# A change to a kernel

A Trainium2 kernel in Tile. Each change is traced through the code before it is run; then its result is given, and at the end why.

## The inputs

From the reference program:

~~~python
D_MODEL = 1024
BATCH = 1
SEQ = 1024
DEPTH = 1
SSD_EXPAND = 2
SSD_D_INNER = SSD_EXPAND * D_MODEL
SSD_HEAD_DIM = 64
SSD_N_HEADS = SSD_D_INNER // SSD_HEAD_DIM
SSD_N_GROUPS = 4
SSD_HEADS_PER_GROUP = SSD_N_HEADS // SSD_N_GROUPS
SSD_D_STATE = 128
SSD_CONV_WIDTH = 4
SSD_CHUNK = 128
SSD_CONV_DIM = SSD_D_INNER + 2 * SSD_N_GROUPS * SSD_D_STATE
DT_MIN = 1e-3
DT_MAX = 1e-1
SC_WIDTH = D_MODEL
SC_CONV_WIDTH = 3
N_BRANCHES = 2
D_FF = 2816
FFN_CONV_WIDTH = 3
EPS = 1e-6
IN_SPLIT_SIZES = (SSD_D_INNER, SSD_CONV_DIM, SSD_N_HEADS,
                  SC_WIDTH, SC_WIDTH, SC_WIDTH, N_BRANCHES * D_MODEL)
D_IN_PROJ = sum(IN_SPLIT_SIZES)
kernel_name = "hybrid_ssd_shortconv_adaln_block"
_drawn_inputs = setup_inputs
def setup_inputs(seed: int = 0) -> dict:
    key = jax.random.key(seed)
    ks = jax.random.split(key, 32)
    f32 = jnp.float32
    def dense(k, fan_in, fan_out, scale=1.0):
        return jax.random.normal(k, (DEPTH, fan_in, fan_out), f32) * (scale * fan_in ** -0.5)
    def gain(k, n):
        return 1.0 + 0.05 * jax.random.normal(k, (DEPTH, n), f32)
    def small(k, shape, s=0.02):
        return s * jax.random.normal(k, shape, f32)
    u = jax.random.uniform(ks[8], (DEPTH, SSD_N_HEADS), f32)
    dt0 = jnp.exp(u * (np.log(DT_MAX) - np.log(DT_MIN)) + np.log(DT_MIN))
    dt_bias = dt0 + jnp.log(-jnp.expm1(-dt0))
    a_log = jnp.log(jax.random.uniform(ks[9], (DEPTH, SSD_N_HEADS), f32, 1.0, 16.0))
    return {
        "x": jax.random.normal(ks[0], (BATCH, SEQ, D_MODEL), f32),
        "c": jax.random.normal(ks[1], (BATCH, D_MODEL), f32),
        "ada_w": dense(ks[2], D_MODEL, 6 * D_MODEL, 0.5),
        "ada_b": small(ks[3], (DEPTH, 6 * D_MODEL)),
        "mix_pre_g": gain(ks[4], D_MODEL),
        "mix_post_g": gain(ks[5], D_MODEL),
        "w_in": dense(ks[6], D_MODEL, D_IN_PROJ),
        "ssd_conv_w": jax.random.normal(ks[7], (DEPTH, SSD_CONV_WIDTH, SSD_CONV_DIM), f32) * SSD_CONV_WIDTH ** -0.5,
        "ssd_conv_b": small(ks[10], (DEPTH, SSD_CONV_DIM)),
        "ssd_dt_bias": dt_bias,
        "ssd_a_log": a_log,
        "ssd_d": 1.0 + 0.1 * jax.random.normal(ks[11], (DEPTH, SSD_N_HEADS), f32),
        "ssd_norm_g": gain(ks[12], SSD_D_INNER),
        "w_ssd_out": dense(ks[13], SSD_D_INNER, D_MODEL),
        "sc_conv_w": jax.random.normal(ks[14], (DEPTH, SC_CONV_WIDTH, SC_WIDTH), f32) * SC_CONV_WIDTH ** -0.5,
        "w_sc_out": dense(ks[15], SC_WIDTH, D_MODEL),
        "w_o": dense(ks[16], D_MODEL, D_MODEL),
        "ffn_pre_g": gain(ks[17], D_MODEL),
        "ffn_post_g": gain(ks[18], D_MODEL),
        "w_up": dense(ks[19], D_MODEL, 2 * D_FF),
        "ffn_conv_w": jax.random.normal(ks[20], (DEPTH, FFN_CONV_WIDTH, 2 * D_FF), f32) * FFN_CONV_WIDTH ** -0.5,
        "ffn_conv_b": small(ks[21], (DEPTH, 2 * D_FF)),
        "w_down": dense(ks[22], D_FF, D_MODEL),
    }
def setup_inputs(seed=0):
    import zlib
    import numpy as np
    out = dict(_drawn_inputs(seed))
    spreads = {}
    factors = {'mix_post_g': 3.4,
     'ssd_conv_b': 8.0,
     'ssd_d': 4.643,
     'ssd_norm_g': 6.223,
     'ffn_pre_g': 2.99,
     'ffn_post_g': 3.975,
     'ffn_conv_b': 7.261}
    for name, (base, spread) in spreads.items():
        noise = np.random.default_rng([zlib.crc32(name.encode()), seed]).standard_normal(out[name].shape)
        drawn = base * np.exp(spread * noise) if base else spread * noise
        out[name] = __import__('jax').numpy.asarray(drawn.astype(out[name].dtype))
    for name, factor in factors.items():
        out[name] = (out[name] * factor).astype(out[name].dtype)
    return out
~~~

## The kernel

This version passes the check below.

~~~python
from contextlib import ExitStack
import concourse.bass as bass
import concourse.tile as tile
from concourse import mybir
from concourse.masks import make_identity
from concourse._compat import with_exitstack
F32 = mybir.dt.float32
F32R = mybir.dt.float32r
BF16 = mybir.dt.bfloat16
AF = mybir.ActivationFunctionType
ALU = mybir.AluOpType
P = 128
T = 1024
D = 1024
KT = D // P
NG = 4
NCH = 8
DFF = 2816
KF = DFF // P
EPS = 1e-6
PACK = [
    ("c", 8), ("ada_b", 48), ("mix_pre_g", 8), ("ffn_pre_g", 8),
    ("mix_post_g", 8), ("ffn_post_g", 8), ("norm_g", 16),
    ("ssd_d", 16), ("ssd_w", 96), ("ssd_b", 24), ("sc_w", 24), ("ffn_w", 132),
    ("ffn_b", 44), ("dt_bias", 1), ("a_log", 1),
]
@with_exitstack
def hybrid_kernel(ctx: ExitStack, tc: tile.TileContext, x, pack, ada_w, w_in,
                  w_ssd, w_sc, w_o, w_up, w_down, out):
    nc = tc.nc
    V, S, G, PE, SY = nc.vector, nc.scalar, nc.gpsimd, nc.tensor, nc.sync
    const = ctx.enter_context(tc.tile_pool(name="const", bufs=1))
    rawp = ctx.enter_context(tc.tile_pool(name="rawp", bufs=4))
    ev = ctx.enter_context(tc.tile_pool(name="ev", bufs=4))
    qp = ctx.enter_context(tc.tile_pool(name="qp", bufs=10))
    act = ctx.enter_context(tc.tile_pool(name="act", bufs=36))
    small = ctx.enter_context(tc.tile_pool(name="small", bufs=4))
    dram = ctx.enter_context(tc.tile_pool(name="dram", bufs=1, space=bass.MemoryType.DRAM))
    class Scope:
        def __init__(self):
            self.es = ExitStack()
        def pool(self, name, bufs, **kw):
            return self.es.enter_context(tc.tile_pool(name=name, bufs=bufs, **kw))
        def psum(self, name, bufs):
            return self.pool(name, bufs, space=bass.MemoryType.PSUM)
        def close(self):
            self.es.close()
    cur = {}
    def evt(name):
        return ev.tile([P, T], F32, tag="ev", name=name)
    def qt(name):
        return qp.tile([P, 512], F32, tag="q", name=name)
    def bank(name):
        return cur["sp"].tile([P, 512], F32, tag="sp", name=name)
    npack = sum(n for _, n in PACK)
    pk = const.tile([P, npack], F32, name="pk")
    SY.dma_start(pk, pack)
    cv = {}
    off = 0
    for nm, n in PACK:
        cv[nm] = pk[:, off:off + n]
        off += n
    ident = const.tile([P, P], F32, name="ident")
    make_identity(nc, ident)
    ones = const.tile([P, P], F32, name="ones")
    G.memset(ones, 1.0)
    nhalf = const.tile([P, 1], F32, name="nhalf")
    G.memset(nhalf, -0.5)
    xbc_d = [dram.tile([P, 6, T], F32, name=f"xbc_d{g}") for g in range(NG)]
    z_d = [dram.tile([P, 4, T], F32, name=f"z_d{g}") for g in range(NG)]
    y_d = [dram.tile([P, 4, T], F32, name=f"y_d{g}") for g in range(NG)]
    ysc_d = [dram.tile([P, T], F32, name=f"ysc_d{i}") for i in range(KT)]
    gate_d = [dram.tile([P, T], F32, name=f"gate_d{i}") for i in range(16)]
    f_d = [dram.tile([P, T], F32, name=f"f_d{i}") for i in range(KF)]
    x1_d = [dram.tile([P, D], F32, name=f"x1_d{i}") for i in range(NCH)]
    g_d = [dram.tile([P, D], F32, name=f"g_d{i}") for i in range(2)]
    h2_d = [dram.tile([P, 512], F32, name=f"h2_d{k}") for k in range(KT)]
    a21_d = [dram.tile([P, 512], F32, name=f"a21_d{k}") for k in range(4)]
    acs_d = dram.tile([NCH, 32, P], F32, name="acs_d")
    def rstd_from(ss, n, name):
        m = small.tile([P, 1], F32, tag="ms", name=name + "_m")
        V.tensor_scalar(m, ss, 1.0 / n, EPS, op0=ALU.mult, op1=ALU.add)
        r = small.tile([P, 1], F32, tag="rstd", name=name)
        G.tensor_tensor(r, m, nhalf, op=ALU.pow)
        return r
    def load_raw(src, name):
        raw = rawp.tile([P, T], F32, tag="raw", name=name + "_raw")
        SY.dma_start(raw, src)
        return raw
    def split(src, hi, lo):
        S.copy(hi, src)
        V.tensor_sub(lo, src, hi.bitcast(F32))
    def load_split(src, name):
        raw = load_raw(src, name)
        hi = cur["wp"].tile([P, T], F32R, tag="hi", name=name + "_hi")
        lo = cur["wp"].tile([P, T], F32R, tag="lo", name=name + "_lo")
        split(raw, hi, lo)
        return [(hi[:, k * P:(k + 1) * P], lo[:, k * P:(k + 1) * P]) for k in range(8)]
    def small_split(src, name):
        hi = cur["ws"].tile([P, 512], F32R, tag="whi", name=name + "_hi")
        lo = cur["ws"].tile([P, 512], F32R, tag="wlo", name=name + "_lo")
        split(src, hi, lo)
        return [(hi[:, k * P:(k + 1) * P], lo[:, k * P:(k + 1) * P]) for k in range(4)]
    def gemm_into(ps, A, W):
        n = len(A)
        for k in range(n):
            wh, wl = W[k]
            for th in range(2):
                ah, al = A[k][th]
                PE.matmul(ps[th], wh, ah, start=(k == 0), stop=False)
                PE.matmul(ps[th], wh, al, start=False, stop=False)
            for th in range(2):
                PE.matmul(ps[th], wl, A[k][th][0], start=False, stop=(k == n - 1))
    def gemm(A, W, name):
        ps = cur["pm"].tile([P, 2, 512], F32, tag="mm", name=name)
        gemm_into([ps[:, 0, :], ps[:, 1, :]], A, W)
        return ps.rearrange("p a b -> p (a b)")
    def product(ps, A, W, first):
        for k in range(4):
            wh, wl = W[k]
            ah, al = A[k]
            skip = not first
            PE.matmul(ps, wh, ah, start=(first and k == 0), stop=False, skip_group_check=skip)
            PE.matmul(ps, wh, al, start=False, stop=False, skip_group_check=skip)
            PE.matmul(ps, wl, ah, start=False, stop=(k == 3), skip_group_check=skip)
    def pair(A, src0, src1, name):
        r0 = load_raw(src0, name + "_0")
        r1 = load_raw(src1, name + "_1")
        b11, b21, b12, b22 = r0[:, 0:512], r0[:, 512:T], r1[:, 0:512], r1[:, 512:T]
        w11 = small_split(b11, name + "_b11")
        w21 = small_split(b21, name + "_b21")
        def tt(n):
            return cur["ws"].tile([P, 512], F32, tag="t", name=f"{name}_{n}", bufs=3)
        t1 = tt("t1")
        V.tensor_sub(t1, b12, b11)
        w1 = small_split(t1, name + "_t1")
        t2 = tt("t2")
        V.tensor_sub(t2, b22, t1)
        w2 = small_split(t2, name + "_t2")
        w22 = small_split(b22, name + "_b22")
        t3 = tt("t3")
        V.tensor_sub(t3, b22, b12)
        w3 = small_split(t3, name + "_t3")
        t4 = tt("t4")
        V.tensor_sub(t4, b21, t2)
        w4 = small_split(t4, name + "_t4")
        p1 = bank(name + "_p1")
        p2 = bank(name + "_p2")
        p5 = bank(name + "_p5")
        u0 = evt(name + "_u0")
        u1 = evt(name + "_u1")
        product(p1, A["11"], w11, True)
        q1 = qt(name + "_q1")
        S.copy(q1, p1)
        product(p2, A["12"], w21, True)
        V.tensor_tensor(u0[:, 0:512], p2, q1, op=ALU.add)
        product(p5, A["s1"], w1, True)
        q5 = qt(name + "_q5")
        S.copy(q5, p5)
        product(p1, A["s2"], w2, False)
        q6 = qt(name + "_q6")
        S.copy(q6, p1)
        product(p5, A["s4"], w22, False)
        V.tensor_tensor(u1[:, 0:512], p5, q6, op=ALU.add)
        product(p1, A["s3"], w3, False)
        V.tensor_tensor(u1[:, 512:T], p1, q5, op=ALU.add)
        product(p1, A["22"], w4, False)
        S.copy(u0[:, 512:T], p1)
        return u0, u1
    def new_act(name, pool=None):
        if pool is None:
            return act.tile([P, 512], F32R, tag="act", name=name)
        return pool.tile([P, 512], F32R, tag="sx", name=name)
    def split_act(src, name, pool=None):
        d = (new_act(name + "h", pool), new_act(name + "l", pool))
        split(src, *d)
        return d
    csil = const.tile([P, 8], F32, name="csil")
    S.activation(csil, cv["c"], AF.Silu)
    def ada_chan(i, name):
        acc = [qt(f"{name}_acc{h}") for h in range(2)]
        for k in range(KT):
            pc = load_raw(ada_w[k * P:(k + 1) * P, i * D:(i + 1) * D], f"{name}_p{k}")
            for h in range(2):
                src = pc[:, h * 512:h * 512 + 512]
                if k == 0:
                    V.tensor_scalar(acc[h], src, csil[:, 0:1], None, op0=ALU.mult)
                else:
                    V.scalar_tensor_tensor(acc[h], src, csil[:, k:k + 1], acc[h], op0=ALU.mult, op1=ALU.add)
        ps = cur["ax"].tile([P, 512], F32, tag=cur["axt"], name=name + "_ps")
        for j in range(KT):
            PE.matmul(ps[:, j:j + 1], acc[j // 4][:, (j % 4) * P:(j % 4 + 1) * P], ones[:, 0:1], start=True, stop=True)
        r = const.tile([P, 8], F32, name=name + "_c")
        V.tensor_add(r, ps[:, 0:8], cv["ada_b"][:, i * 8:(i + 1) * 8])
        return r
    def plus_one(r, g):
        V.scalar_tensor_tensor(r, r, 1.0, cv[g], op0=ALU.add, op1=ALU.mult)
        return r
    def ada_gate(i, g, dst, name):
        r = ada_chan(i, name)
        V.tensor_mul(r, r, cv[g])
        for hf in range(2):
            d = qt(f"{name}_d{hf}")
            for j in range(4):
                V.tensor_scalar(d[:, j * P:(j + 1) * P], ident, r[:, hf * 4 + j:hf * 4 + j + 1], None, op0=ALU.mult)
            ps = bank(f"{name}_ps{hf}")
            PE.matmul(ps, ones, d, start=True, stop=True)
            e = qt(f"{name}_e{hf}")
            S.copy(e, ps)
            SY.dma_start(dst[:, hf * 512:hf * 512 + 512], e)
    junk = const.tile([P, D], BF16, name="junk")
    def sumsq(src, name):
        ss = small.tile([P, 1], F32, tag="ss", name=name)
        S.activation(junk, src, AF.Square, accum_out=ss)
        return ss
    def channels(tiles, th, s, b, name):
        for k in range(KT):
            ps = bank(f"{name}_t{th}_{k}")
            for j in range(4):
                PE.transpose(ps[:, j * P:(j + 1) * P], tiles[j][:, k * P:(k + 1) * P], ident)
            t = qt(f"{name}_a{th}_{k}")
            S.activation(t, ps, AF.Identity, scale=s[:, k:k + 1], bias=b[:, k:k + 1])
            yield t
    def build_lower(ts, A, name, plain=None):
        keep = {"21": [], "s1": []}
        for k, t in enumerate(ts):
            if k < 4:
                u = cur["sx"].tile([P, 512], F32, tag="sx", name=f"{name}_k21_{k}")
                G.tensor_copy(u, t)
                keep["21"].append(u)
                if plain is not None:
                    SY.dma_start(a21_d[k], t)
                    plain.append(split_act(t, f"{name}21_{k}", cur["sx"]))
            else:
                A["22"].append(split_act(t, f"{name}22_{k}"))
                u = cur["sx"].tile([P, 512], F32, tag="sx", name=f"{name}_ks1_{k}")
                G.tensor_tensor(u, t, keep["21"][k - 4], op=ALU.add)
                keep["s1"].append(u)
                A["s1"].append(split_act(u, f"{name}s1_{k}"))
        return keep
    def build_upper(ts, A, keep, name):
        for k, t in enumerate(ts):
            if k < 4:
                A["11"].append(split_act(t, f"{name}11_{k}"))
                s2t, s3t = keep["s1"][k], keep["21"][k]
                G.tensor_tensor(s2t, s2t, t, op=ALU.subtract)
                A["s2"].append(split_act(s2t, f"{name}s2_{k}", None if k < 2 else cur["sx"]))
                G.tensor_tensor(s3t, t, s3t, op=ALU.subtract)
                A["s3"].append(split_act(s3t, f"{name}s3_{k}", cur["sx"]))
            else:
                A["12"].append(split_act(t, f"{name}12_{k}"))
                G.tensor_tensor(t, t, keep["s1"][k - 4], op=ALU.subtract)
                A["s4"].append(split_act(t, f"{name}s4_{k}", cur["sx"]))
    def operands():
        return {n: [] for n in ("11", "12", "22", "s1", "s2", "s3", "s4")}
    def pair_scope():
        ph = Scope()
        cur["sx"] = ph.pool("sx", 20)
        cur["ws"] = ph.pool("ws", 7)
        cur["sp"] = ph.psum("b7", 7)
        cur["ax"], cur["axt"] = ph.psum("ax", 1), "ax"
        return ph
    ph = pair_scope()
    tokS = const.tile([P, NCH, 4, 32], F32, name="tokS")
    def load_x(th):
        xs = []
        for j in range(4):
            i = th * 4 + j
            xt = evt(f"x{i}")
            SY.dma_start(xt, x[i * P:(i + 1) * P, :])
            r = rstd_from(sumsq(xt, f"xss{i}"), D, f"xr{i}")
            V.tensor_scalar(xt, xt, r, None, op0=ALU.mult)
            xs.append(xt)
        return xs
    xs = load_x(1)
    s1 = plus_one(ada_chan(1, "sc1"), "mix_pre_g")
    sh1 = ada_chan(0, "sh1")
    A1 = operands()
    a21 = []
    keep = build_lower(channels(xs, 1, s1, sh1, "h"), A1, "h", a21)
    build_upper(channels(load_x(0), 0, s1, sh1, "h"), A1, keep, "h")
    def dt_gemm():
        raw = load_raw(w_in[0], "wdt")
        W = small_split(raw[:, 0:512], "wdt0") + small_split(raw[:, 512:T], "wdt1")
        pss = [bank("dtps0"), bank("dtps1")]
        Ap = [(A1["11"][k], a21[k]) for k in range(4)] + [(A1["12"][k], A1["22"][k]) for k in range(4)]
        gemm_into(pss, Ap, W)
        for th in range(2):
            S.activation(dtv[:, th * 512:th * 512 + 512], pss[th], AF.Identity, bias=cv["dt_bias"])
    def dt_phase():
        nega = const.tile([P, 1], F32, name="nega")
        S.activation(nega, cv["a_log"], AF.Exp)
        V.tensor_scalar(nega, nega, -1.0, None, op0=ALU.mult)
        for th in range(2):
            v = dtv[:, th * 512:th * 512 + 512]
            e = qt(f"dt_e{th}")
            V.scalar_tensor_tensor(e, v, -1.0, v, op0=ALU.mult, op1=ALU.min)
            S.activation(e, e, AF.Exp)
            u = qt(f"dt_u{th}")
            V.tensor_scalar(u, e, 1.0, None, op0=ALU.add)
            l = qt(f"dt_l{th}")
            S.activation(l, u, AF.Ln)
            V.tensor_scalar(v, v, 0.0, None, op0=ALU.max)
            V.tensor_add(v, v, l)
            V.scalar_tensor_tensor(e, u, -1.0, e, op0=ALU.add, op1=ALU.subtract)
            V.reciprocal(u, u)
            V.tensor_mul(e, e, u)
            V.tensor_sub(v, v, e)
            a = qt(f"dt_a{th}")
            V.tensor_scalar(a, v, nega, None, op0=ALU.mult)
            cs = qt(f"dt_cs{th}")
            for c in range(4):
                sl = slice(c * P, (c + 1) * P)
                V.tensor_tensor_scan(cs[:, sl], ones, a[:, sl], 0.0, op0=ALU.mult, op1=ALU.add)
            SY.dma_start(acs_d[th * 4:th * 4 + 4].rearrange("c h l -> h c l"),
                         cs[0:32, :].rearrange("h (c l) -> h c l", c=4))
            st = qt(f"dt_st{th}")
            S.copy(st[0:32, :], cs[0:32, :])
            V.tensor_copy(st[32:64, :], v[32:64, :])
            S.activation(st[64:96, :], cs[64:96, :], AF.Exp)
            for c in range(4):
                sl = slice(c * P, (c + 1) * P)
                S.activation(st[96:128, sl], cs[96:128, sl], AF.Exp, scale=-1.0,
                             bias=cs[96:128, c * P + P - 1:c * P + P])
            ps = bank(f"tokps{th}")
            for j in range(4):
                PE.transpose(ps[:, j * P:(j + 1) * P], st[:, j * P:(j + 1) * P], ident)
            V.tensor_copy(tokS[:, th * 4:th * 4 + 4], ps.rearrange("p (c q h) -> p c q h", c=4, q=4))
    dtv = evt("dtv")
    dt_gemm()
    def xbc_pair(g, j):
        us = pair(A1, w_in[1 + g * 10 + j], w_in[1 + g * 10 + j + 1], f"x{g}_{j}")
        for o in range(2):
            u = us[o]
            t = g * 6 + j + o
            w = cv["ssd_w"][:, t * 4:t * 4 + 4]
            v = evt(f"xv{t}")
            S.activation(v, u, AF.Identity, scale=w[:, 3:4], bias=cv["ssd_b"][:, t:t + 1])
            for k in (2, 1, 0):
                s = 3 - k
                V.scalar_tensor_tensor(v[:, s:], u[:, :T - s], w[:, k:k + 1], v[:, s:], op0=ALU.mult, op1=ALU.add)
            S.activation(v, v, AF.Silu)
            SY.dma_start(xbc_d[g][:, j + o, :], v)
    def z_pair(g, j):
        us = pair(A1, w_in[1 + g * 10 + 6 + j], w_in[1 + g * 10 + 7 + j], f"z{g}_{j}")
        for o in range(2):
            S.activation(us[o], us[o], AF.Silu)
            SY.dma_start(z_d[g][:, j + o, :], us[o])
    for g in range(NG):
        for j in range(0, 6, 2):
            xbc_pair(g, j)
        if g == 0:
            dt_phase()
        for j in range(0, 4, 2):
            z_pair(g, j)
    ph.close()
    wps = Scope()
    cur["wp"] = wps.pool("wp", 2)
    pss = Scope()
    cur["pm"] = pss.psum("pm", 2)
    cur["sp"] = pss.psum("sp", 4)
    cur["ax"], cur["axt"] = cur["sp"], "sp"
    for k in range(4):
        t = qt(f"a21r{k}")
        SY.dma_start(t, a21_d[k])
        a21[k] = split_act(t, f"a21b_{k}")
    A1p = [(A1["11"][k], a21[k]) for k in range(4)] + [(A1["12"][k], A1["22"][k]) for k in range(4)]
    ph = Scope()
    ld = ph.pool("ld", 2)
    sw = ph.pool("sw", 1)
    mask = sw.tile([P, P], F32, name="mask")
    G.memset(mask, 1.0)
    G.affine_select(out=mask, in_=mask, pattern=[[1, P]], base=0, channel_multiplier=-1,
                    compare_op=ALU.is_ge, fill=0.0)
    def bc(ap, n):
        return ap.unsqueeze(2).to_broadcast([P, ap.shape[1], n])
    pend = []
    def ssd_late():
        pn, y2, r, nm, yo, g, c = pend.pop(0)
        rs = sw.tile([P, P], F32, tag="rs", name=f"rs{nm}", bufs=2)
        V.tensor_scalar(rs, ident, r, None, op0=ALU.mult)
        tc.keep_in_program_order(PE.matmul(pn[:, 0:P], ones, rs, start=True, stop=True))
        V.tensor_tensor(y2, y2, pn[:, 0:P].unsqueeze(1).to_broadcast([P, 4, P]), op=ALU.mult)
        if c % 2 == 1:
            SY.dma_start(y_d[g][:, :, (c - 1) * P:(c + 1) * P], yo)
    def ssd_group(g):
        state = None
        xb = zt = yo = None
        for c in range(NCH):
            nm = f"{g}_{c}"
            if c % 2 == 0:
                tsl = slice(c * P, c * P + 256)
                xb = ld.tile([P, 6, 256], F32, tag="xb", name=f"xb{nm}")
                SY.dma_start(xb, xbc_d[g][:, :, tsl])
                zt = ld.tile([P, 4, 256], F32, tag="zt", name=f"zt{nm}")
                SY.dma_start(zt, z_d[g][:, :, tsl])
                yo = ld.tile([P, 4, 256], F32, tag="yo", name=f"yo{nm}")
            cs = slice((c % 2) * P, (c % 2) * P + P)
            hs = slice(g * 8, g * 8 + 8)
            E = ld.tile([P, 8, P], F32, tag="E", name=f"E{nm}")
            SY.dma_start(E.rearrange("p h l -> p (h l)"),
                         acs_d[c, hs, :].rearrange("h l -> (h l)").partition_broadcast(P))
            if c < NCH - 1 and c > 0:
                cd = small.tile([P, 8], F32, tag="cd", name=f"cd{nm}")
                S.activation(cd, E[:, :, P - 1], AF.Exp)
            tS = tokS[:, c]
            ps = bank(f"xT{nm}")
            for i in range(4):
                PE.transpose(ps[:, i * P:(i + 1) * P], xb[:, i, cs], ident)
            xdt = sw.tile([P, 8, 64], F32, tag="xdt", name=f"xdt{nm}", bufs=2)
            V.tensor_tensor(xdt, ps.rearrange("p (h d) -> p h d", h=8), bc(tS[:, 1, hs], 64), op=ALU.mult)
            pb = bank(f"BT{nm}")
            PE.matmul(pb[:, P:2 * P], xb[:, 4, cs], xb[:, 5, cs], start=True, stop=True)
            sm = sw.tile([P, P], F32, tag="sm", name=f"sm{nm}")
            V.tensor_tensor(sm, pb[:, P:2 * P], mask, op=ALU.mult)
            if c < NCH - 1:
                PE.transpose(pb[:, 0:P], xb[:, 4, cs], ident)
                Bt = sw.tile([P, P], F32, tag="Bt", name=f"Bt{nm}")
                S.copy(Bt, pb[:, 0:P])
                xw = sw.tile([P, 8, 64], F32, tag="xw", name=f"xw{nm}")
                G.tensor_tensor(xw, xdt, bc(tS[:, 3, hs], 64), op=ALU.mult)
            for h in range(8):
                V.tensor_scalar(E[:, h, :], E[:, h, :], tS[:, 0, g * 8 + h:g * 8 + h + 1], 0.0,
                                op0=ALU.subtract, op1=ALU.min)
            S.activation(E, E, AF.Exp)
            V.tensor_tensor(E, E, sm.unsqueeze(1).to_broadcast([P, 8, P]), op=ALU.mult)
            pd = bank(f"yd{nm}")
            for h in range(8):
                PE.matmul(pd[:, h * 64:(h + 1) * 64], E[:, h, :], xdt[:, h, :], start=True, stop=True)
            y = sw.tile([P, 512], F32, tag="y", name=f"y{nm}", bufs=2)
            if c > 0:
                po = bank(f"yoff{nm}")
                PE.matmul(po, xb[:, 5, cs], state, start=True, stop=True)
                V.tensor_tensor(y.rearrange("p (h d) -> p h d", h=8), po.rearrange("p (h d) -> p h d", h=8),
                                bc(tS[:, 2, hs], 64), op=ALU.mult)
                V.tensor_tensor(y, pd, y, op=ALU.add)
            else:
                S.copy(y, pd)
            if c < NCH - 1:
                pst = bank(f"st{nm}")
                PE.matmul(pst, Bt, xw.rearrange("p h d -> p (h d)"), start=True, stop=True)
                ns = sw.tile([P, 512], F32, tag="state", name=f"state{nm}", bufs=2)
                if c > 0:
                    G.tensor_tensor(ns.rearrange("p (h d) -> p h d", h=8),
                                    state.rearrange("p (h d) -> p h d", h=8), bc(cd, 64), op=ALU.mult)
                    V.tensor_tensor(ns, pst, ns, op=ALU.add)
                else:
                    S.copy(ns, pst)
                state = ns
            pt = bank(f"yT{nm}")
            for i in range(4):
                ins = PE.transpose(pt[:, i * P:(i + 1) * P], y[:, i * P:(i + 1) * P], ident)
            tc.keep_in_program_order(ins)
            if pend:
                ssd_late()
            y2 = yo[:, :, cs]
            for i in range(4):
                V.scalar_tensor_tensor(yo[:, i, cs], xb[:, i, cs], cv["ssd_d"][:, g * 4 + i:g * 4 + i + 1],
                                       pt[:, i * P:(i + 1) * P], op0=ALU.mult, op1=ALU.add)
            V.tensor_tensor(y2, y2, zt[:, :, cs], op=ALU.mult)
            sq = sw.tile([P, 4, P], F32, tag="sq", name=f"sq{nm}", bufs=2)
            S.activation(sq, y2, AF.Square)
            V.tensor_tensor(sq[:, 0:2, :], sq[:, 0:2, :], sq[:, 2:4, :], op=ALU.add)
            V.tensor_tensor(sq[:, 0, :], sq[:, 0, :], sq[:, 1, :], op=ALU.add)
            pn = bank(f"nrm{nm}")
            PE.matmul(pn[:, P:P + 1], sq[:, 0, :], ones[:, 0:1], start=True, stop=True)
            r = rstd_from(pn[:, P:P + 1], 512, f"yr{nm}")
            pend.append((pn, y2, r, nm, yo, g, c))
    def sc_tile(i):
        W = load_split(w_in[41 + i * 3], f"wsc{i}")
        pc = gemm(A1p, W, f"scc{i}")
        ct = evt(f"sct{i}")
        S.copy(ct, pc)
        W = load_split(w_in[41 + i * 3 + 1], f"wsh{i}")
        ph = gemm(A1p, W, f"sch{i}")
        V.tensor_tensor(ct, ph, ct, op=ALU.mult)
        w = cv["sc_w"][:, i * 3:i * 3 + 3]
        u = evt(f"scu{i}")
        S.activation(u, ct, AF.Copy, scale=w[:, 2:3])
        for k in (1, 0):
            s = 2 - k
            V.scalar_tensor_tensor(u[:, s:], ct[:, :T - s], w[:, k:k + 1], u[:, s:], op0=ALU.mult, op1=ALU.add)
        W = load_split(w_in[41 + i * 3 + 2], f"wsb{i}")
        pb = gemm(A1p, W, f"scb{i}")
        V.tensor_tensor(u, pb, u, op=ALU.mult)
        SY.dma_start(ysc_d[i], u)
    def gate_tile(i):
        W = load_split(w_in[65 + i], f"wg{i}")
        ps = gemm(A1p, W, f"gps{i}")
        u = evt(f"gu{i}")
        S.activation(u, ps, AF.Tanh, scale=0.5)
        SY.dma_start(gate_d[i], u)
    jobs = [(sc_tile, i) for i in range(8)] + [(gate_tile, i) for i in range(16)]
    cuts = [0, 4, 8, 12, 24]
    for g in range(NG):
        ssd_group(g)
        if g == NG - 1:
            ssd_late()
        for fn, i in jobs[cuts[g]:cuts[g + 1]]:
            fn(i)
        if g == 0:
            ada_gate(2, "mix_post_g", g_d[0], "gt1")
        elif g == 1:
            s2 = plus_one(ada_chan(4, "sc2"), "ffn_pre_g")
        elif g == 2:
            sh2 = ada_chan(3, "sh2")
            ada_gate(5, "ffn_post_g", g_d[1], "gt2")
    ph.close()
    cur["pm"] = cur["sp"] = None
    pss.close()
    pss = Scope()
    cur["pm"] = pss.psum("pm3", 3)
    cur["sp"] = pss.psum("sp2", 2)
    ph = Scope()
    b2 = ph.pool("b2", 27)
    gp = ph.pool("gp", 1)
    G1 = gp.tile([P, D], F32, name="G1")
    SY.dma_start(G1, g_d[0])
    def slot(pool, name):
        if pool is act:
            return act.tile([P, 512], F32R, tag="act", name=name)
        return pool.tile([P, 512], F32R, tag="b2", name=name)
    def reload_split(src, g, pool, name):
        t = qt(name + "_r")
        SY.dma_start(t, src)
        d = (slot(pool, name + "h"), slot(pool, name + "l"))
        if g is None:
            split(t, *d)
        else:
            S.activation(d[0], t, AF.Copy, scale=g)
            V.scalar_tensor_tensor(d[1], t, g, d[0].bitcast(F32), op0=ALU.mult, op1=ALU.subtract)
        return d
    def mm3(ps, A, W, k, n):
        (ah, al), (wh, wl) = A, W
        PE.matmul(ps, wh, ah, start=(k == 0), stop=False)
        PE.matmul(ps, wh, al, start=False, stop=False)
        PE.matmul(ps, wl, ah, start=False, stop=(k == n - 1))
    def branches(th):
        tsl = slice(th * 512, th * 512 + 512)
        Ay = [reload_split(y_d[k // 4][:, k % 4, tsl], cv["norm_g"][:, k:k + 1], b2 if k < 13 else act, f"y{th}_{k}")
              for k in range(16)]
        As = [reload_split(ysc_d[k][:, tsl], None, act, f"ys{th}_{k}") for k in range(KT)]
        mix = []
        for i in range(KT):
            gts = []
            for o in range(2):
                gt = qt(f"gt{th}_{i}_{o}")
                SY.dma_start(gt, gate_d[2 * i + o][:, tsl])
                gts.append(gt)
            ps = cur["pm"].tile([P, 2, 512], F32, tag="mm", name=f"bps{th}_{i}")
            for h in range(2):
                W = load_split(w_ssd[h * 8 + i], f"wy{th}_{i}_{h}")
                for k in range(8):
                    mm3(ps[:, 0, :], Ay[h * 8 + k], W[k], h * 8 + k, 16)
            W = load_split(w_sc[i], f"ws{th}_{i}")
            for k in range(8):
                mm3(ps[:, 1, :], As[k], W[k], k, 8)
            for o in range(2):
                V.scalar_tensor_tensor(gts[o], gts[o], 1.0, ps[:, o, :], op0=ALU.add, op1=ALU.mult)
            V.tensor_add(gts[0], gts[0], gts[1])
            pool = act if i < 7 else b2
            d = (slot(pool, f"mix{th}_{i}h"), slot(pool, f"mix{th}_{i}l"))
            S.activation(d[0], gts[0], AF.Copy, scale=0.5)
            V.scalar_tensor_tensor(d[1], gts[0], 0.5, d[0].bitcast(F32), op0=ALU.mult, op1=ALU.subtract)
            mix.append(d)
        return mix
    def out_pair(th, jp, mix):
        xts, pss_ = [], []
        for j in (2 * jp, 2 * jp + 1):
            i = th * 4 + j
            pss_.append(cur["pm"].tile([P, 2, 512], F32, tag="mm", name=f"ops{i}"))
        for k in range(KT):
            raw = load_raw(w_o[k * P:(k + 1) * P, :], f"wo{th}_{jp}_{k}")
            wh = cur["wp"].tile([P, T], F32R, tag="hi", name=f"woh{th}_{jp}_{k}")
            wl = cur["wp"].tile([P, T], F32R, tag="lo", name=f"wol{th}_{jp}_{k}")
            split(raw, wh, wl)
            mh, ml = mix[k]
            for q in range(2):
                js = slice((2 * jp + q) * P, (2 * jp + q + 1) * P)
                ps = pss_[q]
                for oh in range(2):
                    os = slice(oh * 512, oh * 512 + 512)
                    PE.matmul(ps[:, oh, :], mh[:, js], wh[:, os], start=(k == 0), stop=False)
                    PE.matmul(ps[:, oh, :], mh[:, js], wl[:, os], start=False, stop=False)
                for oh in range(2):
                    os = slice(oh * 512, oh * 512 + 512)
                    PE.matmul(ps[:, oh, :], ml[:, js], wh[:, os], start=False, stop=(k == KT - 1))
        res = []
        for q in range(2):
            i = th * 4 + 2 * jp + q
            xt = load_raw(x[i * P:(i + 1) * P, :], f"xr{i}")
            pf = pss_[q].rearrange("p a b -> p (a b)")
            r = rstd_from(sumsq(pf, f"oss{i}"), D, f"or{i}")
            t = evt(f"ot{i}")
            V.scalar_tensor_tensor(t, pf, r, G1, op0=ALU.mult, op1=ALU.mult)
            V.tensor_add(t, t, xt)
            SY.dma_start(x1_d[i], t)
            r2 = rstd_from(sumsq(t, f"o2s{i}"), D, f"o2r{i}")
            V.tensor_scalar(t, t, r2, None, op0=ALU.mult)
            res.append(t)
        return res
    m1 = branches(1)
    xn = out_pair(1, 0, m1) + out_pair(1, 1, m1)
    for k, t in enumerate(channels(xn, 1, s2, sh2, "f")):
        SY.dma_start(h2_d[k], t)
    m0 = branches(0)
    xn = out_pair(0, 0, m0) + out_pair(0, 1, m0)
    ph.close()
    pss.close()
    wps.close()
    ph = pair_scope()
    A2 = operands()
    def lower():
        for k in range(KT):
            t = qt(f"h2r{k}")
            SY.dma_start(t, h2_d[k])
            yield t
    keep = build_lower(lower(), A2, "f")
    build_upper(channels(xn, 0, s2, sh2, "f"), A2, keep, "f")
    for i in range(KF):
        us = pair(A2, w_up[2 * i], w_up[2 * i + 1], f"u{i}")
        vs = []
        for j in range(2):
            t = j * KF + i
            w = cv["ffn_w"][:, t * 3:t * 3 + 3]
            v = evt(f"uv{i}_{j}")
            S.activation(v, us[j], AF.Identity, scale=w[:, 2:3], bias=cv["ffn_b"][:, t:t + 1])
            for k in (1, 0):
                s = 2 - k
                V.scalar_tensor_tensor(v[:, s:], us[j][:, :T - s], w[:, k:k + 1], v[:, s:], op0=ALU.mult, op1=ALU.add)
            if j == 0:
                S.activation(v, v, AF.Silu)
            vs.append(v)
        V.tensor_mul(vs[0], vs[0], vs[1])
        SY.dma_start(f_d[i], vs[0])
    ph.close()
    ph = Scope()
    wd = ph.pool("wd", 5)
    fa = ph.pool("fa", 14)
    gp = ph.pool("gp", 1)
    cur["sp"] = ph.psum("b8", 8)
    G2 = gp.tile([P, D], F32, name="G2")
    SY.dma_start(G2, g_d[1])
    LAST = 5
    def down_mm(pss, op, j, k):
        fh, fl, wh, wl = op
        js = slice(j * P, (j + 1) * P)
        for oh in range(2):
            os = slice(oh * 512, oh * 512 + 512)
            PE.matmul(pss[j][oh], fh[:, js], wh[:, os], start=(k == 0), stop=False)
            PE.matmul(pss[j][oh], fh[:, js], wl[:, os], start=False, stop=False)
        for oh in range(2):
            os = slice(oh * 512, oh * 512 + 512)
            PE.matmul(pss[j][oh], fl[:, js], wh[:, os], start=False, stop=(k == KF - 1))
    for th in range(2):
        pss = [[bank(f"dps{th}_{j}_{oh}") for oh in range(2)] for j in range(4)]
        ops = []
        for k in range(KF):
            raw = qt(f"fr{th}_{k}")
            SY.dma_start(raw, f_d[k][:, th * 512:th * 512 + 512])
            fh = new_act(f"fh{th}_{k}")
            if k % 2:
                fl = fa.tile([P, 512], F32R, tag="fa", name=f"fl{th}_{k}")
            else:
                fl = new_act(f"fl{th}_{k}")
            split(raw, fh, fl)
            wr = load_raw(w_down[k * P:(k + 1) * P, :], f"wd{th}_{k}")
            wh = wd.tile([P, T], F32R, tag="hi", name=f"wd_hi{th}_{k}")
            wl = wd.tile([P, T], F32R, tag="lo", name=f"wd_lo{th}_{k}")
            split(wr, wh, wl)
            ops.append((fh, fl, wh, wl))
            if k < KF - LAST:
                for j in range(4):
                    down_mm(pss, ops[k], j, k)
        for j in range(4):
            i = th * 4 + j
            for k in range(KF - LAST, KF):
                down_mm(pss, ops[k], j, k)
            xt = load_raw(x1_d[i], f"x1r{i}")
            t = evt(f"dt{i}")
            S.copy(t[:, 0:512], pss[j][0])
            V.tensor_copy(t[:, 512:T], pss[j][1])
            r = rstd_from(sumsq(t, f"dss{i}"), D, f"dr{i}")
            V.scalar_tensor_tensor(t, t, r, G2, op0=ALU.mult, op1=ALU.mult)
            V.tensor_add(t, t, xt)
            SY.dma_start(out[0, i * P:(i + 1) * P, :], t)
    ph.close()
def _layout(a):
    import numpy as np
    def g(n):
        return np.asarray(a[n])
    def cm(v):
        return v.reshape(-1, P).T
    xbc0, dt0, b0, c0, h0, g0 = 2048, 5120, 5152, 6176, 7200, 8224
    w = g("w_in")[0]
    cols = []
    for gi in range(NG):
        cols += [xbc0 + gi * 512 + j * P for j in range(4)]
        cols += [xbc0 + 2048 + gi * P, xbc0 + 2560 + gi * P]
        cols += [gi * 512 + j * P for j in range(4)]
    for i in range(8):
        cols += [c0 + i * P, h0 + i * P, b0 + i * P]
    for i in range(8):
        cols += [g0 + i * P, g0 + 1024 + i * P]
    def tiles(m, cs):
        return np.stack([m[:, c:c + P].reshape(-1, P, P).transpose(1, 0, 2).reshape(P, -1) for c in cs])
    wdt = w[:, dt0:dt0 + 32]
    wdt = np.concatenate([wdt] * 4, axis=1)
    w_in = np.concatenate([tiles(wdt, [0]), tiles(w, cols)])
    ws = g("w_ssd_out")[0]
    oc = [i * P for i in range(8)]
    w_ssd = np.concatenate([tiles(ws[:1024], oc), tiles(ws[1024:], oc)])
    w_sc = tiles(g("w_sc_out")[0], oc)
    w_up = tiles(g("w_up")[0], [j * DFF + i * P for i in range(KF) for j in range(2)])
    order = []
    for gi in range(NG):
        order += [gi * 4 + j for j in range(4)] + [16 + gi, 20 + gi]
    def conv(v, order=None):
        k, n = v.shape
        r = v.reshape(k, n // P, P).transpose(2, 1, 0)
        if order is not None:
            r = r[:, order]
        return r.reshape(P, -1)
    parts = {
        "c": cm(g("c")[0]),
        "ada_b": cm(g("ada_b")[0]),
        "mix_pre_g": cm(g("mix_pre_g")[0]),
        "ffn_pre_g": cm(g("ffn_pre_g")[0]),
        "mix_post_g": cm(g("mix_post_g")[0]),
        "ffn_post_g": cm(g("ffn_post_g")[0]),
        "norm_g": cm(g("ssd_norm_g")[0]),
        "ssd_d": cm(np.repeat(g("ssd_d")[0], 64)),
        "ssd_w": conv(g("ssd_conv_w")[0], order),
        "ssd_b": cm(g("ssd_conv_b")[0])[:, order],
        "sc_w": conv(g("sc_conv_w")[0]),
        "ffn_w": conv(g("ffn_conv_w")[0]),
        "ffn_b": cm(g("ffn_conv_b")[0]),
        "dt_bias": np.tile(g("ssd_dt_bias")[0], 4)[:, None],
        "a_log": np.tile(g("ssd_a_log")[0], 4)[:, None],
    }
    for n, k in PACK:
        assert parts[n].shape == (P, k), (n, parts[n].shape)
    pack = np.concatenate([parts[n] for n, _ in PACK], axis=1)
    arrs = [g("x")[0], pack, g("ada_w")[0], w_in, w_ssd, w_sc, g("w_o")[0], w_up, g("w_down")[0]]
    return [np.ascontiguousarray(v) for v in arrs]
_NAMES = ["x", "pack", "ada_w", "w_in", "w_ssd", "w_sc", "w_o", "w_up", "w_down"]
def kernel(**inputs):
    import concourse.bacc as _bacc
    from concourse.bass_utils import run_bass_kernel_spmd as _run
    nc = _bacc.Bacc("TRN2", target_bir_lowering=False, num_devices=1)
    arrays, args = {}, []
    for name, a in zip(_NAMES, _layout(inputs)):
        arrays[f"in_{name}_dram"] = a
        args.append(nc.dram_tensor(f"in_{name}_dram", a.shape, mybir.dt.from_np(a.dtype), kind="ExternalInput").ap())
    args.append(nc.dram_tensor("out_0_dram", (1, T, D), F32, kind="ExternalOutput").ap())
    with tile.TileContext(nc) as tc:
        hybrid_kernel(tc, *args)
    r = _run(nc, [arrays], core_ids=[0])
    return r.results[0]["out_0_dram"]
~~~

## The check

Each version is built for the chip and then run in the instruction-level simulator with its race detector on. The run must end, and the outputs must be finite and agree with the reference within bounds. A version can fail by a data race, a semaphore race, a deadlock, NaN or inf, wrong values, a read of memory that it has not written, or a refusal by the build. The simulator fills memory that was never written with NaN and refuses most reads of bytes that still belong to an earlier tile. Tile gives a tile its slot at its first write; tiles of one tag take their slots in the order in which the code first writes them, while other ready work may be reordered; a deadlock over slots is found when the kernel is built. The race detector takes semaphore waits and drains, with what follows from them, as order. Queue order serves between TensorE's matmuls and transposes, except in the row-tile case below; on another engine it does not order a compute instruction's write after an earlier compute instruction's read, whatever the distance. It also counts as data races, when nothing orders them, two engines on one PSUM bank and 32-partition quadrant, reads included; two matmuls from different row tiles of one tiling mode into one bank and quadrant; and two Pool instructions in which different Q7 cores both read or both write the same 16 partitions, the cores being counted from each operand's start partition. A wait on an engine's compute instruction covers its earlier compute instructions. Most reads of SBUF or PSUM bytes last written under another tensor's name are refused, padding included.

## Change 1, to the kernel above

~~~diff
--- before.py
+++ after.py
@@ -122,7 +122,9 @@
             skip = not first
             PE.matmul(ps, wh, ah, start=(first and k == 0), stop=False, skip_group_check=skip)
             PE.matmul(ps, wh, al, start=False, stop=False, skip_group_check=skip)
-            PE.matmul(ps, wl, ah, start=False, stop=(k == 3), skip_group_check=skip)
+            ins = PE.matmul(ps, wl, ah, start=False, stop=(k == 3), skip_group_check=skip)
+        return ins
+    last = [None]
     def pair(A, src0, src1, name):
         r0 = load_raw(src0, name + "_0")
         r1 = load_raw(src1, name + "_1")
@@ -164,7 +166,7 @@
         V.tensor_tensor(u1[:, 0:512], p5, q6, op=ALU.add)
         product(p1, A["s3"], w3, False)
         V.tensor_tensor(u1[:, 512:T], p1, q5, op=ALU.add)
-        product(p1, A["22"], w4, False)
+        last[0] = product(p1, A["22"], w4, False)
         S.copy(u0[:, 512:T], p1)
         return u0, u1
     def new_act(name, pool=None):
@@ -177,12 +179,17 @@
         return d
     csil = const.tile([P, 8], F32, name="csil")
     S.activation(csil, cv["c"], AF.Silu)
-    def ada_chan(i, name):
+    def ada_chan(i, name, early=False):
         acc = [qt(f"{name}_acc{h}") for h in range(2)]
         for k in range(KT):
-            pc = load_raw(ada_w[k * P:(k + 1) * P, i * D:(i + 1) * D], f"{name}_p{k}")
+            if not early:
+                pc = load_raw(ada_w[k * P:(k + 1) * P, i * D:(i + 1) * D], f"{name}_p{k}")
             for h in range(2):
-                src = pc[:, h * 512:h * 512 + 512]
+                if early:
+                    src = cur["ws"].tile([P, 512], F32, tag="whi", name=f"{name}_p{k}_{h}")
+                    SY.dma_start(src, ada_w[k * P:(k + 1) * P, i * D + h * 512:i * D + h * 512 + 512])
+                else:
+                    src = pc[:, h * 512:h * 512 + 512]
                 if k == 0:
                     V.tensor_scalar(acc[h], src, csil[:, 0:1], None, op0=ALU.mult)
                 else:
@@ -213,28 +220,29 @@
         ss = small.tile([P, 1], F32, tag="ss", name=name)
         S.activation(junk, src, AF.Square, accum_out=ss)
         return ss
-    def channels(tiles, th, s, b, name):
+    def channels(tiles, th, s, b, name, low=False):
         for k in range(KT):
             ps = bank(f"{name}_t{th}_{k}")
             for j in range(4):
                 PE.transpose(ps[:, j * P:(j + 1) * P], tiles[j][:, k * P:(k + 1) * P], ident)
-            t = qt(f"{name}_a{th}_{k}")
+            if th == 1 and k < 4 and low:
+                t = cur["sx"].tile([P, 512], F32, tag="sx", name=f"{name}_k21_{k}")
+            else:
+                t = qt(f"{name}_a{th}_{k}")
             S.activation(t, ps, AF.Identity, scale=s[:, k:k + 1], bias=b[:, k:k + 1])
             yield t
     def build_lower(ts, A, name, plain=None):
         keep = {"21": [], "s1": []}
         for k, t in enumerate(ts):
             if k < 4:
-                u = cur["sx"].tile([P, 512], F32, tag="sx", name=f"{name}_k21_{k}")
-                G.tensor_copy(u, t)
-                keep["21"].append(u)
+                keep["21"].append(t)
                 if plain is not None:
                     SY.dma_start(a21_d[k], t)
                     plain.append(split_act(t, f"{name}21_{k}", cur["sx"]))
             else:
                 A["22"].append(split_act(t, f"{name}22_{k}"))
                 u = cur["sx"].tile([P, 512], F32, tag="sx", name=f"{name}_ks1_{k}")
-                G.tensor_tensor(u, t, keep["21"][k - 4], op=ALU.add)
+                V.tensor_add(u, t, keep["21"][k - 4])
                 keep["s1"].append(u)
                 A["s1"].append(split_act(u, f"{name}s1_{k}"))
         return keep
@@ -266,19 +274,24 @@
         xs = []
         for j in range(4):
             i = th * 4 + j
-            xt = evt(f"x{i}")
-            SY.dma_start(xt, x[i * P:(i + 1) * P, :])
+            src = x[i * P:(i + 1) * P, :]
+            if th:
+                xt = evt(f"x{i}")
+                SY.dma_start(xt, src)
+            else:
+                xt = load_raw(src, f"x{i}")
             r = rstd_from(sumsq(xt, f"xss{i}"), D, f"xr{i}")
             V.tensor_scalar(xt, xt, r, None, op0=ALU.mult)
             xs.append(xt)
         return xs
-    xs = load_x(1)
-    s1 = plus_one(ada_chan(1, "sc1"), "mix_pre_g")
-    sh1 = ada_chan(0, "sh1")
+    xs1 = load_x(1)
+    s1 = plus_one(ada_chan(1, "sc1", True), "mix_pre_g")
+    xs0 = load_x(0)
+    sh1 = ada_chan(0, "sh1", True)
     A1 = operands()
     a21 = []
-    keep = build_lower(channels(xs, 1, s1, sh1, "h"), A1, "h", a21)
-    build_upper(channels(load_x(0), 0, s1, sh1, "h"), A1, keep, "h")
+    keep = build_lower(channels(xs1, 1, s1, sh1, "h", True), A1, "h", a21)
+    build_upper(channels(xs0, 0, s1, sh1, "h"), A1, keep, "h")
     def dt_gemm():
         raw = load_raw(w_in[0], "wdt")
         W = small_split(raw[:, 0:512], "wdt0") + small_split(raw[:, 512:T], "wdt1")
@@ -315,16 +328,19 @@
             SY.dma_start(acs_d[th * 4:th * 4 + 4].rearrange("c h l -> h c l"),
                          cs[0:32, :].rearrange("h (c l) -> h c l", c=4))
             st = qt(f"dt_st{th}")
-            S.copy(st[0:32, :], cs[0:32, :])
+            S.mul(st[0:32, :], cs[0:32, :], -1.0)
             V.tensor_copy(st[32:64, :], v[32:64, :])
-            S.activation(st[64:96, :], cs[64:96, :], AF.Exp)
+            S.copy(st[64:96, :], cs[64:96, :])
             for c in range(4):
                 sl = slice(c * P, (c + 1) * P)
                 S.activation(st[96:128, sl], cs[96:128, sl], AF.Exp, scale=-1.0,
                              bias=cs[96:128, c * P + P - 1:c * P + P])
+            yield st
+    def dt_finish(sts):
+        for th in range(2):
             ps = bank(f"tokps{th}")
             for j in range(4):
-                PE.transpose(ps[:, j * P:(j + 1) * P], st[:, j * P:(j + 1) * P], ident)
+                tc.keep_in_program_order(PE.transpose(ps[:, j * P:(j + 1) * P], sts[th][:, j * P:(j + 1) * P], ident))
             V.tensor_copy(tokS[:, th * 4:th * 4 + 4], ps.rearrange("p (c q h) -> p c q h", c=4, q=4))
     dtv = evt("dtv")
     dt_gemm()
@@ -350,9 +366,12 @@
         for j in range(0, 6, 2):
             xbc_pair(g, j)
         if g == 0:
-            dt_phase()
+            sts = list(dt_phase())
         for j in range(0, 4, 2):
             z_pair(g, j)
+        if g == 1:
+            tc.keep_in_program_order(last[0])
+            dt_finish(sts)
     ph.close()
     wps = Scope()
     cur["wp"] = wps.pool("wp", 2)
@@ -369,15 +388,15 @@
     ld = ph.pool("ld", 2)
     sw = ph.pool("sw", 1)
     mask = sw.tile([P, P], F32, name="mask")
-    G.memset(mask, 1.0)
+    G.memset(mask, 0.0)
     G.affine_select(out=mask, in_=mask, pattern=[[1, P]], base=0, channel_multiplier=-1,
-                    compare_op=ALU.is_ge, fill=0.0)
+                    compare_op=ALU.is_ge, fill=-1e30)
     def bc(ap, n):
         return ap.unsqueeze(2).to_broadcast([P, ap.shape[1], n])
     pend = []
     def ssd_late():
         pn, y2, r, nm, yo, g, c = pend.pop(0)
-        rs = sw.tile([P, P], F32, tag="rs", name=f"rs{nm}", bufs=2)
+        rs = sw.tile([P, P], F32, tag="rs", name=f"rs{nm}")
         V.tensor_scalar(rs, ident, r, None, op0=ALU.mult)
         tc.keep_in_program_order(PE.matmul(pn[:, 0:P], ones, rs, start=True, stop=True))
         V.tensor_tensor(y2, y2, pn[:, 0:P].unsqueeze(1).to_broadcast([P, 4, P]), op=ALU.mult)
@@ -400,6 +419,10 @@
             E = ld.tile([P, 8, P], F32, tag="E", name=f"E{nm}")
             SY.dma_start(E.rearrange("p h l -> p (h l)"),
                          acs_d[c, hs, :].rearrange("h l -> (h l)").partition_broadcast(P))
+            if c > 0:
+                Cs = sw.tile([P, 8, P], F32, tag="Cs", name=f"Cs{nm}", bufs=2)
+                S.activation(Cs, E, AF.Exp)
+                V.tensor_tensor(Cs, Cs, xb[:, 5, cs].unsqueeze(1).to_broadcast([P, 8, P]), op=ALU.mult)
             if c < NCH - 1 and c > 0:
                 cd = small.tile([P, 8], F32, tag="cd", name=f"cd{nm}")
                 S.activation(cd, E[:, :, P - 1], AF.Exp)
@@ -412,45 +435,39 @@
             pb = bank(f"BT{nm}")
             PE.matmul(pb[:, P:2 * P], xb[:, 4, cs], xb[:, 5, cs], start=True, stop=True)
             sm = sw.tile([P, P], F32, tag="sm", name=f"sm{nm}")
-            V.tensor_tensor(sm, pb[:, P:2 * P], mask, op=ALU.mult)
+            S.copy(sm, pb[:, P:2 * P])
             if c < NCH - 1:
                 PE.transpose(pb[:, 0:P], xb[:, 4, cs], ident)
                 Bt = sw.tile([P, P], F32, tag="Bt", name=f"Bt{nm}")
                 S.copy(Bt, pb[:, 0:P])
                 xw = sw.tile([P, 8, 64], F32, tag="xw", name=f"xw{nm}")
                 G.tensor_tensor(xw, xdt, bc(tS[:, 3, hs], 64), op=ALU.mult)
+            V.tensor_tensor(E, E, mask.unsqueeze(1).to_broadcast([P, 8, P]), op=ALU.add)
             for h in range(8):
-                V.tensor_scalar(E[:, h, :], E[:, h, :], tS[:, 0, g * 8 + h:g * 8 + h + 1], 0.0,
-                                op0=ALU.subtract, op1=ALU.min)
-            S.activation(E, E, AF.Exp)
+                S.activation(E[:, h, :], E[:, h, :], AF.Exp, bias=tS[:, 0, g * 8 + h:g * 8 + h + 1])
             V.tensor_tensor(E, E, sm.unsqueeze(1).to_broadcast([P, 8, P]), op=ALU.mult)
-            pd = bank(f"yd{nm}")
-            for h in range(8):
-                PE.matmul(pd[:, h * 64:(h + 1) * 64], E[:, h, :], xdt[:, h, :], start=True, stop=True)
-            y = sw.tile([P, 512], F32, tag="y", name=f"y{nm}", bufs=2)
-            if c > 0:
-                po = bank(f"yoff{nm}")
-                PE.matmul(po, xb[:, 5, cs], state, start=True, stop=True)
-                V.tensor_tensor(y.rearrange("p (h d) -> p h d", h=8), po.rearrange("p (h d) -> p h d", h=8),
-                                bc(tS[:, 2, hs], 64), op=ALU.mult)
-                V.tensor_tensor(y, pd, y, op=ALU.add)
-            else:
-                S.copy(y, pd)
+            pt = bank(f"y{nm}")
+            for j in range(4):
+                def ymm(o, lhs, rhs, first, last):
+                    return PE.matmul(pt[o * 64:o * 64 + 64, j * P:j * P + P], lhs[:, 2 * j + o, :], rhs[:, 2 * j + o, :],
+                                     start=first, stop=last)
+                for o in range(2):
+                    ins = ymm(o, xdt, E, True, c == 0)
+                if c > 0:
+                    for o in range(2):
+                        ins = ymm(o, state, Cs, False, True)
+            tc.keep_in_program_order(ins)
             if c < NCH - 1:
                 pst = bank(f"st{nm}")
                 PE.matmul(pst, Bt, xw.rearrange("p h d -> p (h d)"), start=True, stop=True)
-                ns = sw.tile([P, 512], F32, tag="state", name=f"state{nm}", bufs=2)
+                pst = pst.rearrange("p (h d) -> p h d", h=8)
+                ns = sw.tile([P, 8, 64], F32, tag="state", name=f"state{nm}", bufs=2)
                 if c > 0:
-                    G.tensor_tensor(ns.rearrange("p (h d) -> p h d", h=8),
-                                    state.rearrange("p (h d) -> p h d", h=8), bc(cd, 64), op=ALU.mult)
+                    G.tensor_tensor(ns, state, bc(cd, 64), op=ALU.mult)
                     V.tensor_tensor(ns, pst, ns, op=ALU.add)
                 else:
                     S.copy(ns, pst)
                 state = ns
-            pt = bank(f"yT{nm}")
-            for i in range(4):
-                ins = PE.transpose(pt[:, i * P:(i + 1) * P], y[:, i * P:(i + 1) * P], ident)
-            tc.keep_in_program_order(ins)
             if pend:
                 ssd_late()
             y2 = yo[:, :, cs]
@@ -458,7 +475,7 @@
                 V.scalar_tensor_tensor(yo[:, i, cs], xb[:, i, cs], cv["ssd_d"][:, g * 4 + i:g * 4 + i + 1],
                                        pt[:, i * P:(i + 1) * P], op0=ALU.mult, op1=ALU.add)
             V.tensor_tensor(y2, y2, zt[:, :, cs], op=ALU.mult)
-            sq = sw.tile([P, 4, P], F32, tag="sq", name=f"sq{nm}", bufs=2)
+            sq = sw.tile([P, 4, P], F32, tag="sq", name=f"sq{nm}")
             S.activation(sq, y2, AF.Square)
             V.tensor_tensor(sq[:, 0:2, :], sq[:, 0:2, :], sq[:, 2:4, :], op=ALU.add)
             V.tensor_tensor(sq[:, 0, :], sq[:, 0, :], sq[:, 1, :], op=ALU.add)
@@ -535,11 +552,14 @@
         PE.matmul(ps, wh, ah, start=(k == 0), stop=False)
         PE.matmul(ps, wh, al, start=False, stop=False)
         PE.matmul(ps, wl, ah, start=False, stop=(k == n - 1))
-    def branches(th):
+    def branch_loads(th):
         tsl = slice(th * 512, th * 512 + 512)
         Ay = [reload_split(y_d[k // 4][:, k % 4, tsl], cv["norm_g"][:, k:k + 1], b2 if k < 13 else act, f"y{th}_{k}")
               for k in range(16)]
         As = [reload_split(ysc_d[k][:, tsl], None, act, f"ys{th}_{k}") for k in range(KT)]
+        return Ay, As
+    def branches(th, Ay, As):
+        tsl = slice(th * 512, th * 512 + 512)
         mix = []
         for i in range(KT):
             gts = []
@@ -599,11 +619,13 @@
             V.tensor_scalar(t, t, r2, None, op0=ALU.mult)
             res.append(t)
         return res
-    m1 = branches(1)
-    xn = out_pair(1, 0, m1) + out_pair(1, 1, m1)
+    m1 = branches(1, *branch_loads(1))
+    xn = out_pair(1, 0, m1)
+    ops0 = branch_loads(0)
+    xn += out_pair(1, 1, m1)
     for k, t in enumerate(channels(xn, 1, s2, sh2, "f")):
         SY.dma_start(h2_d[k], t)
-    m0 = branches(0)
+    m0 = branches(0, *ops0)
     xn = out_pair(0, 0, m0) + out_pair(0, 1, m0)
     ph.close()
     pss.close()
@@ -612,7 +634,10 @@
     A2 = operands()
     def lower():
         for k in range(KT):
-            t = qt(f"h2r{k}")
+            if k < 4:
+                t = cur["sx"].tile([P, 512], F32, tag="sx", name=f"h2r{k}")
+            else:
+                t = qt(f"h2r{k}")
             SY.dma_start(t, h2_d[k])
             yield t
     keep = build_lower(lower(), A2, "f")
~~~

### Trace

1. Hunks in order.
 - `product` returns its last matmul, and `last[0]` holds it.
 - `ada_chan(early=True)` loads halves into `ws` tag "whi".
 - `channels(low=True)` writes k<4 into "sx". `build_lower` keeps `t` itself and adds on V.
 - `load_x(0)` uses tag "raw" and moves before `sh1`.
 - `dt_phase` becomes a generator; `dt_finish` runs after g==1; `st` rows 0-31 are negated and rows 64-95 copied.
 - `mask` becomes 0/-1e30, and `rs` and `sq` drop to one buffer.
 - New `Cs` (two buffers). `yd`, `yoff`, `yT` and `y` give way to one bank `pt` filled by `ymm`. `state` becomes 3-D.
 - `branch_loads(0)` moves ahead of `out_pair(1,1)`.
 - `h2r` for k<4 goes to "sx".

2. Early `ada_chan`. Each "whi" tile is 512 fp32, the size of the F32R tiles of that tag. The DMA fills it whole, one V op reads it, and it is released. 16 tiles through 7 slots cycle freely. `acc` takes two q slots per call, four for both calls, of ten.

3. Does `load_x(0)` in "raw" starve anyone? Four tiles fill all four slots until the th=0 `channels` transposes finish. Between these, `sh1` takes "whi" and `build_lower` takes no raw. The next raw is `wdt`, after `build_upper`. The th=0 channels need eight q tiles of ten: k<4 are freed after the s3 subtraction, while k=4..7 may wait for "sx". So raw comes free and `dt_gemm` can run.

4. "sx" has 20 slots. Lower part: 4 k21 + 8 a21 + 4 ks1 = 16. Upper part: s3 and s2 splits follow in code order, and s4 ones after. Late ones exceed 20 until `dt_gemm` reads a21. `dt_gemm` needs "11", "12", "22" and a21; the first three are in "act" (36 = 8·4 + 4 of s2) and are not behind the "sx" queue. The first-write order in "sx" (k21, h, l) is the former one with the copy dropped. `s3t` is overwritten in place after its DMA and split readers, a tracked dependence. In the second phase `h2r` for k<4 is in "sx", and 4 + 4 tiles precede the splits.

5. `dt_phase`. Can holding `dt_st0` and `dt_st1` until the end of g==1 jam "q"? Th=1 needs 6 tiles beside `dt_st0`, 7 of 10. Afterwards 8 slots remain, and each pair writes q1, q5 and q6. Must slots be reused in rotation? `dtv` in the passing code lives through three pairs of four "ev" tiles with four slots, so a free slot suffices. `list(dt_phase())` emits both halves. `dt_finish` transposes are kept after `last[0]`, whose inputs need nothing from `dt_finish`. All 128 rows of `st` are written: 0-31, 32-63, 64-95, 96-127. Nothing reads `tokS` before the SSD phase.

6. SSD arithmetic. `E` holds a[l] on every partition. `mask` is 0 where l-s>=0 and -1e30 below. `exp(E + tS[:,0])` with `S.mul(..., -1.0)` gives exp(a[l]-a[s]), or exp of about -1e30, which is 0, so no inf meets `sm`. `Cs = exp(a[l])·C[n,l]` is computed before `E` is changed in place, as is `cd`; these are write-after-read dependences that Tile tracks. tS[:,2] now has no reader.

7. `ymm` shapes. lhsT is [128,64] and rhs [128,128], giving output [64,128] at partition 0 or 64, columns j·128. Head 2j+o at partitions 64o and column block j is exactly where the old transpose of block i=j put it. `state[n,h,d]` against `Cs[n,h,l]` gives the offset term. Contraction spans all 128 rows, so there are two column tiles and no differing row tiles.

8. Are the accumulation bits safe in one bank? For c=1, j=0: o=0 start (quadrants 0-1), o=1 start (quadrants 2-3), then two adds. The Trainium skill's PSUM page states that `first_mm` clears bits in the bank only on the quadrants written, so o=1 does not clear o=0. j=1's start comes after j=0's adds and clears finished groups only; their data stay. At c=7 the same holds, and at c=0 there are no adds.

9. Could j=1's start be moved ahead of j=0's add while `state` is late? That would clear j=0's bits and lose the diagonal term. Tile's bank-level tracking covers one tensor's same-bank pairs, and two TensorE accesses get queue order, in code order; all these writes go to `pt`. That closes it, though the disjoint columns make this the most exposed point.

10. Banks of "sp" (4). In chunk c: held `pn` of c-1, then xT, BT, `pt` make 4. `st` waits for xT, freed by `xdt` on V, or BT, freed by ScalarE copies. `ssd_late`'s matmul follows in the kept order, behind the `st` matmul for c<7 and behind `ymm` at c=7; beside that it needs only `r` and `rs`, then frees the old `pn`; the new `pn` comes after. `rs` with one buffer is released by that matmul, and `sq` by the norm matmul. No cycle appears. Readers of `pt` (V) wait for its matmuls, so no bank conflict between engines.

11. Space, SSD scope, bytes per partition. const: 1792+512+512+32+32+192+2048+4096+32 = 9248. raw 16384, ev 16384, q 20480, act 73728, small 512: 136736 so far. wp 16384. ld 2·(6144+4096+4096+4096) = 36864. sw: 512+512+4096+512+512+2048+8192+4096+2048 = 22528. Total 212512, against about 208 KiB. The pair scope of the passing code is 136736 + 40960 + 28672 + 6144 = 212512 as well, so this total is known to fit.

12. `branch_loads(0)`. After `branches(1)`, `m1` holds 14 "act" and 2 "b2". The loads want 22 "act": 36-14 = 22, exact. They want 26 "b2": 27-2 = 25, one short. Is this a deadlock? The last of them, `y0_12l`, waits for `m1[7]`, whose last readers are in `out_pair(1,1)`. That call needs raw, hi/lo, "mm", ev and small, none behind `y0_12l`; its V work can be placed ahead. One q tile (`y0_12_r`) stays held while the remaining loads cycle through nine. `channels(xn,1)` takes q only later, after `out_pair(1,1)`. Hence the wait resolves.

13. Remaining spots. `branches(0)` takes the next `mix` slots after `m1` is released. Pool instructions still start at partition 0 on both sides. `G.tensor_tensor(ns, state, bc(cd,64))` touches SBUF only. `V.tensor_tensor` with `mask` or `xb` has both inputs starting at partition 0.

14. Weighing. No certain fault was met. The riskiest new access is the interleaved `ymm` accumulation in bank `pt`, closed by quadrant-wise clearing plus TensorE order on one tile; second is the one-short "b2" count, closed by `m1[7]` being released in `out_pair(1,1)`. The forecast is a pass.

Verdict before the run: it passes the check (chance of passing: 80 in 100).

### Result

The version passed the check.

## Why change 1 passed

A near version produced NaN or inf:

~~~text
NonfiniteError: dt.float32@E0_0_3809_set+768:[[1024, 128], [1, 128]]_acted has 13 nonfinite elements, 0.079345703125%
~~~

From that version to this one:

~~~diff
--- before.py
+++ after.py
@@ -389,7 +389,7 @@
     sw = ph.pool("sw", 1)
     mask = sw.tile([P, P], F32, name="mask")
-    G.memset(mask, 1.0)
+    G.memset(mask, 0.0)
     G.affine_select(out=mask, in_=mask, pattern=[[1, P]], base=0, channel_multiplier=-1,
-                    compare_op=ALU.is_ge, fill=0.0)
+                    compare_op=ALU.is_ge, fill=-1e30)
     def bc(ap, n):
         return ap.unsqueeze(2).to_broadcast([P, ap.shape[1], n])
@@ -436,5 +436,5 @@
             PE.matmul(pb[:, P:2 * P], xb[:, 4, cs], xb[:, 5, cs], start=True, stop=True)
             sm = sw.tile([P, P], F32, tag="sm", name=f"sm{nm}")
-            V.tensor_tensor(sm, pb[:, P:2 * P], mask, op=ALU.mult)
+            S.copy(sm, pb[:, P:2 * P])
             if c < NCH - 1:
                 PE.transpose(pb[:, 0:P], xb[:, 4, cs], ident)
@@ -443,7 +443,8 @@
                 xw = sw.tile([P, 8, 64], F32, tag="xw", name=f"xw{nm}")
                 G.tensor_tensor(xw, xdt, bc(tS[:, 3, hs], 64), op=ALU.mult)
+            V.tensor_tensor(E, E, mask.unsqueeze(1).to_broadcast([P, 8, P]), op=ALU.add)
             for h in range(8):
                 S.activation(E[:, h, :], E[:, h, :], AF.Exp, bias=tS[:, 0, g * 8 + h:g * 8 + h + 1])
-            V.scalar_tensor_tensor(E, E, 1.0, sm.unsqueeze(1).to_broadcast([P, 8, P]), op0=ALU.min, op1=ALU.mult)
+            V.tensor_tensor(E, E, sm.unsqueeze(1).to_broadcast([P, 8, P]), op=ALU.mult)
             pt = bank(f"y{nm}")
             for j in range(4):
~~~

The place most easily broken is the exponential of `E` where l < s. The code makes `E` equal a[l]-a[s]. `nega` makes every step of the running sum negative, so where l < s the difference is positive and can pass the fp32 limit of `exp`, about 88.7. The kernel before the change stopped this ahead of `exp` with `op0=ALU.subtract, op1=ALU.min` against 0.0. This version stops it with `V.tensor_tensor(E, E, mask...op=ALU.add)`, where `mask` holds `fill=-1e30` for l < s and 0 elsewhere; those entries reach `exp` at about -1e30 and give 0.

The near version had a 1/0 mask applied to `sm`, and `op0=ALU.min` with 1.0 only after `exp`. Its message names `E0_0` at +768, and 768 = 6·128, so the output is `E[:, 6, :]` of group 0, chunk 0. Thirteen of 16384 elements are 0.0793%, the printed share. Rule from the message: a nonfinite value on the way fails, even where a later line would clamp it. By the code, `min` would turn +inf into 1 and the zero in `sm` would drop it, so harm on a chip is not shown (not run).

The trace in hindsight. Step 6 decided it: "exp of about -1e30, which is 0, so no inf" is the protection that the near version lacked, though the step does not say that the unmasked difference is positive and can overflow. Step 14 ranks `ymm` as the riskiest access instead; the near run broke in `E`. Recounted: 442 packed columns pad to 1792 bytes; both scopes total 212512; act 36-14 = 22; b2 27-2 = 25 against 26; th=1 takes six q tiles beside `dt_st0`. Steps 10 and 12 lean partly on the scheduler's placing of ready work, which is not printed; the pass settles that no build deadlock arose in banks, "b2" or "q".

To carry over. When a causal mask moves across an exponential of a difference of running sums, check that the masked half is bounded before `exp`; a clamp or a zero factor afterwards does not stop the checker seeing inf.
